# Hybrid attention and convolution layer with a top-4 expert mixture

A Trainium2 kernel in raw Bass, and a series of changes to it. Each change is traced through the code, then its result is given.

The kernel runs one layer step for 512 prompt tokens and 8 samples: projections, differential attention (paged for the samples), a 31-tap convolution, and a feed-forward stage with 32 experts and 4 picks per token. Each engine has its own program, and semaphores order them; on Pool and the Vector engine a `Chain` makes the engine wait for an instruction that it has just issued. After routing, Pool writes pair numbers into `slot_table`, reads the table back into `slots`, and the Vector engine derives `slot_tok` from it. For each block of 128 slots Pool gathers token rows into `xg`, the Tensor engine multiplies them with weights that `sp` streams in, and Pool scatters the results to `y_rows`. At the end `sp` loads `y_rows` and the residual rows `x2_rows` for the final sum.

## The inputs

The reference program's inputs, by name, type and shape:

~~~text
x_prompt: float32 [1, 512, 1024]
x_sample: float32 [8, 1, 1024]
cache_k: float32 [1, 320, 128, 4, 2, 64]
cache_v: float32 [1, 320, 128, 4, 128]
state_conv: float32 [1, 8, 30, 512]
page_table: int32 [8, 32]
norm1_w: float32 [1, 1024]
w_in: float32 [1, 1024, 2560]
q_norm_w: float32 [1, 64]
k_norm_w: float32 [1, 64]
lambda_q1: float32 [1, 64]
lambda_k1: float32 [1, 64]
lambda_q2: float32 [1, 64]
lambda_k2: float32 [1, 64]
subln_w: float32 [1, 128]
conv_w: float32 [1, 31, 512]
conv_b: float32 [1, 512]
conv_ln_g: float32 [1, 512]
conv_ln_b: float32 [1, 512]
w_out: float32 [1, 1024, 1024]
norm2_w: float32 [1, 1024]
router_w: float32 [1, 1024, 32]
router_b: float32 [1, 32]
w_gate_up: float32 [1, 32, 1024, 2048]
b_gate_up: float32 [1, 32, 2048]
w_down: float32 [1, 32, 1024, 1024]
b_down: float32 [1, 32, 1024]
~~~

## The kernel

This version passes the check below. Parts that the changes do not touch are left out, as marked.

~~~python
import math
import numpy as np
import concourse.bass as bass
from concourse import mybir
from contextlib import ExitStack
P = 128
D = 1024
KT = D // P
SEQ, NB = 512, 8
TOK = SEQ + NB
TILES = SEQ // P
H, C, QD, VD = 4, 2, 64, 128
HC = H * C
AW = H * VD
CH = 512
CT = CH // P
TAPS = 31
PAGES, PAGE = 32, 128
GP = 2
NG = PAGES // GP
RING = 4
IN_COLS = 2560
E, TOPK, F = 32, 4, 1024
PAIRS = TOK * TOPK
CAP = P
OVF = PAIRS // CAP
BLOCKS = E + OVF
TCOLS = BLOCKS + 1
UNUSED = 1 << 20
LIMIT, ALPHA = 7.0, 1.702
EPS = 1e-6
NEG = -1e30
SM_SCALE = QD ** -0.5
LAM_INIT = 0.8 - 0.6 * math.exp(0.0)
class Chain:
    def __init__(self, eng, sem, base=0):
        self.eng, self.sem, self.base, self.n = eng, sem, base, 0
    def link(self, ins):
        self.n += 1
        ins.then_inc(self.sem, 1)
        self.eng.wait_ge(self.sem, self.base + self.n)
def hybrid_step(nc, x_prompt, x_sample, cache_k, cache_v, state_conv, page_table, norm1_w, w_in,
# ... lines 43 to 46 left out
                h2_rows, x2_rows, y_rows, q_rows, s_new_rows, slot_table):
    fp32, bf16, i32, u32 = mybir.dt.float32, mybir.dt.bfloat16, mybir.dt.int32, mybir.dt.uint32
    ACT = mybir.ActivationFunctionType
    ALU = mybir.AluOpType
    X = mybir.AxisListType.X
    ctx = ExitStack()
    with ctx:
        def sb(name, shape, dt=fp32):
            return ctx.enter_context(nc.sbuf_tensor(name, shape, dt))
        def sem(name):
            return ctx.enter_context(nc.semaphore(name))
        SLOT = 4096
# ... lines 59 to 71 left out
        a_T = rot[:, SEQ:2 * SEQ]
        v_tok = sb("v_tok", [P, TILES, AW])
        u_tok = sb("u_tok", [P, CH])
        q_T = sb("q_T", [P, H, SEQ])
        k_T = sb("k_T", [P, H, SEQ])
        u_T = sb("u_T", [P, CT, TAPS - 1 + SEQ])
        mix = sb("mix", [P, 2 * H * TOK])
        mix_T = mix[:, :].rearrange("p (k n) -> p k n", k=2 * H)
        sext = mix[:, H * TOK:H * TOK + CT * NB * TAPS].rearrange("p (c b j) -> p c b j", c=CT, b=NB)
        norm_b = sb("norm_b", [P, D])
        q_b = sb("q_b", [P, 2, AW])
# ... lines 83 to 121 left out
        iota_o = sb("iota_o", [P, OVF + 1])
        pages_sb = sb("pages_sb", [1, NB * PAGES], i32)
        route = q_T[:, 2:4, :].rearrange("p a n -> p (a n)")
        onehot = route[:, 0:640].rearrange("p (t k e) -> p t k e", t=TILES + 1, k=TOPK)
# ... lines 126 to 130 left out
        gsum = k_T[:, 0, 480:480 + E]
        cnt = k_T[:, 0, 384:480].rearrange("p (a e) -> p a e", e=E)
        r_b = sb("r_b", [P, E])
        iota_e = sb("iota_e", [P, E])
        logit = sb("logit", [P, E])
        top8 = sb("top8", [P, 8])
        idx8 = sb("idx8", [P, 8], u32)
        idxf = sb("idxf", [P, 8])
        gates = sb("gates", [P, TILES + 1, TOPK])
        rankk = sb("rankk", [P, TILES + 1, TOPK])
        PS = [ctx.enter_context(nc.psum_tensor(f"bank{i}", [P, 512], fp32)) for i in range(8)]
        A, T, U, O, M, S7 = PS[0:2], PS[2:4], PS[4], PS[5], PS[6], PS[7]
        bd = q_T[0:E, 0:2, :].rearrange("p a n -> p (a n)")
        g_act = q_T[:, 0, :]
        u_act = q_T[:, 1, :]
        s_act = q_T[:, 2, :]
        act_tok = q_T[:, 3, :]
        act_T = k_T[:, 0:2, :].rearrange("p a (b n) -> p (a b) n", n=P)
        y_sb = k_T[:, 2:4, :].rearrange("p a n -> p (a n)")
        xg = h_tok
        hg_T = h_T
        b_stage = mix[0:96, 0:2 * F]
        b_split = u_T[:, :, :].rearrange("p a n -> p (a n)")[:, 0:F].bitcast(bf16)
        sel = v_tok[:, 0, 0:P // 2].bitcast(bf16)
        pick3 = v_tok[:, 0, 64:64 + E // 2].bitcast(bf16)
        slots = v_tok[:, 1, 0:TCOLS].bitcast(i32)
        slot_tok = v_tok[:, 1, 64:64 + TCOLS].bitcast(i32)
        g_idx = v_tok[:, 1, 128:129].bitcast(i32)
        y_idx = v_tok[:, 1, 129:130].bitcast(i32)
        fill_i = v_tok[:, 1, 130:130 + TCOLS].bitcast(i32)
        e_tab = v_tok[0:1, 1, 192:192 + TCOLS].bitcast(i32)
        n_ovf = v_tok[0:1, 1, 250:251].bitcast(i32)
        addr = v_tok[:, 2, 0:20].bitcast(i32)
        pair_id = v_tok[:, 2, 32:52].bitcast(i32)
        tA = v_tok[:, 3, 0:64]
        tB = v_tok[:, 3, 64:128]
        tC = v_tok[:, 3, 128:192]
        big = y_sb[:, 0:(TILES + 1) * TOPK * E].rearrange("p (t e) -> p t e", e=E)
        out_rows = [wts[:, n * 8192:n * 8192 + 5 * D] for n in range(2)]
        ORDER = [("P", 0), ("C", 0)] + [(kind, s) for s in range(1, TILES + 1) for kind in "PQ"] + \
                [(kind, s) for s in range(1, TILES + 1) for kind in "LWR"] + \
                [("O", 0), ("L", 0), ("W", 0), ("R", 0)]
        USES = {"P": (5, 5, 1), "C": (0, 4, 0), "Q": (8, 5, 0), "L": (0, 0, 0), "W": (2, 0, 0), "R": (2, 2, 1),
                "O": (0, 0, 0)}
        TAIL = [1, 2, 3, 4, 0]
        base, a, t, h = {}, 0, 0, 0
        for part in ORDER:
            base[part] = (a, t, h)
            da, dt_, dh = USES[part[0]]
            if part == ("P", 0):
                dt_ = 3
            a, t, h = a + da, t + dt_, h + dh
        def rows_of(s):
            return NB if s == 0 else P
        def tail_no(s):
            return TAIL.index(s)
        x_rows = [x_sample[:, 0, :]] + [x_prompt[0, n * P:(n + 1) * P, :] for n in range(TILES)]
        row0 = [SEQ] + [n * P for n in range(TILES)]
        v_rows = [conv_tmp[0:NB, :]] + [v_tok[:, n, :] for n in range(TILES)]
        kc = cache_k[0].rearrange("n p h c d -> n p (h c d)")
        vc = cache_v[0].rearrange("n p h d -> n p (h d)")
        new_k_rows = [new_k_s[0, :, 0].rearrange("b h c d -> b (h c d)")] + \
                     [new_k_p[0, 0, n * P:(n + 1) * P].rearrange("b h c d -> b (h c d)") for n in range(TILES)]
        new_v_rows = [new_v_s[0, :, 0].rearrange("b h d -> b (h d)")] + \
                     [new_v_p[0, 0, n * P:(n + 1) * P].rearrange("b h d -> b (h d)") for n in range(TILES)]
# ... lines 196 to 217 left out
        (mean_done, zc_done, zsq_done, var_done, vr_done, zn_done, ez_done, mix_done, x2_done, h2_out,
         logits_done, logit_read, gexp_done, gexp_ask, gate_done, rank_done, rank_read, gT_done, gT_copied,
         bd_in, rw_in, x2_out) = [sem(n) for n in (
             "mean_done", "zc_done", "zsq_done", "var_done", "vr_done", "zn_done", "ez_done", "mix_done",
             "x2_done", "h2_out", "logits_done", "logit_read", "gexp_done", "gexp_ask", "gate_done",
             "rank_done", "rank_read", "gT_done", "gT_copied", "bd_in", "rw_in", "x2_out")]
        (ot_done, otsq_done, otss_done, otr_done) = [sem(n) for n in ("ot_done", "otsq_done", "otss_done",
                                                                      "otr_done")]
        (counts_done, addr_done, table_zeroed, table_written, table_in, meta_out, meta_in, bias_in,
         bias_split, fill_done, idx_done, gathered, y_scattered, pair_done) = [sem(n) for n in (
             "counts_done", "addr_done", "table_zeroed", "table_written", "table_in", "meta_out", "meta_in",
             "bias_in", "bias_split", "fill_done", "idx_done", "gathered", "y_scattered", "pair_done")]
        (xt_full, xt_copied, gu_full, gclip_done, sig_done, act_done, at_full, at_copied, y_full, y_copied,
         sel_done) = [sem(n) for n in ("xt_full", "xt_copied", "gu_full", "gclip_done", "sig_done",
# ... lines 232 to 235 left out
        def after(eng, s, value):
            if isinstance(value, int) and value <= 0:
                return
            eng.wait_ge(s, value)
        def t_view(bank, n):
            return bank[:, :].rearrange("p (i n) -> p i n", n=P)[:, :, 0:n]
        H_PARTS = [p for p in ORDER if USES[p[0]][2]]
        def after_h_tok_read(eng, part):
            no = base[part][2]
            if no:
                k = base[H_PARTS[no - 1]][1] + 1
                eng.wait_ge(t_full[k % 2], k // 2 + 1)
                if H_PARTS[no - 1][0] == "R":
                    eng.wait_ge(h2_out, 16 * (tail_no(H_PARTS[no - 1][1]) + 1))
        def after_h_T_read(eng, part):
            no = base[part][2]
            if no:
                kind, s = H_PARTS[no - 1]
                if kind == "P":
                    k = base[(kind, s)][0] + 4
                    eng.wait_ge(a_full[k % 2], k // 2 + 1)
                else:
                    eng.wait_ge(logits_done, tail_no(s) + 1)
        def filled(full, k):
            return full[k % 2], k // 2 + 1
        SLOTS_OF_STEP = [2 if g % 4 == 3 else 1 for g in range(NG)]
        V_OF_STEP = {3: (0, 1), 4: (2, 3), 5: (4, 5), **{g: (g,) for g in range(6, NG)}}
        def run_with_samples(step, mixer):
            for b in range(-1, NB):
                for g in range(NG):
                    step(b, g)
                    for _ in range(SLOTS_OF_STEP[g]):
                        next(mixer, None)
            for _ in mixer:
                pass
        w_slot = [wts[:, n * SLOT:(n + 1) * SLOT] for n in range(6)]
        CHUNK_SLOT = [2, 3, 4, 5, 0, 1]
# ... lines 273 to 275 left out
        def _(sp):
# ... lines 277 to 281 left out
            def load_pages(ring, full, cache, used, first_page, r, need):
                if need is not None:
                    sp.wait_ge(used, need)
                for p in range(GP):
                    page = sp.value_load(pages_sb[0:1, bass.ds(first_page + p, 1)],
                                         min_val=0, max_val=cache.shape[0] - 1)
                    sp.dma_start(ring[:, r, p, :],
                                 cache[bass.ds(page, 1)].rearrange("a p n -> (a p) n")).then_inc(full[r], 16)
            def load_q(b, even):
                sp.dma_start(q_b[:, 0 if even else 1, :],
                             q_rows[bass.ds(b, 1), :].rearrange("a n -> (a n)").partition_broadcast(P)
                             ).then_inc(qb_in, 16)
            def load_k(b, four, r, first=False):
                g = four * RING + r
                load_pages(k_ring, k_full, kc, kred_done, b * PAGES + g * GP, r,
                           None if first else b * NG + (g + 1 - RING))
            def load_v(b, four, r, first=False):
                g = four * RING + r
                load_pages(v_ring, v_full, vc, pv_done, b * PAGES + g * GP, r,
                           None if first else b * NG + (g + 1 - RING))
            def step(b, first=False, last=False):
                for half in range(2):
                    if first and half == 0:
# ... lines 305 to 317 left out
            load_q(0, True)
            load_q(1, False)
            for r in range(RING):
                load_k(0, 0, r, True)
# ... lines 322 to 332 left out
            def load_chunk(c, e):
                if c < 4:
                    half, kq = c // 2, c % 2
                    for part in range(2):
                        n0 = part * F + half * 512
                        src = w_gate_up[0][bass.ds(e, 1), kq * 512:(kq + 1) * 512, n0:n0 + 512].rearrange(
                            "a (k p) n -> (a p) k n", p=P)
                        sp.dma_start(gu_chunk[c][:, :, part, :], src).then_inc(w_full[c], 16)
                else:
                    q = c - 4
                    src = w_down[0][bass.ds(e, 1), q * 512:(q + 1) * 512, :].rearrange(
                        "a (k p) n -> (a p) k n", p=P)
                    sp.dma_start(dn_chunk[q], src).then_inc(w_full[c], 16)
            k, n = filled(a_full, base[("P", TILES)][0] + 4)
            sp.wait_ge(k, n)
            for c in range(3):
                load_chunk(c, 0)
            sp.wait_ge(kred_done, NB * NG)
            load_chunk(3, 0)
            k, n = filled(a_full, base[("W", 0)][0] + 1)
            sp.wait_ge(k, n)
            for c in range(4, 6):
                load_chunk(c, 0)
            with sp.Fori(1, E) as i:
                for c in range(6):
                    sp.wait_ge(w_used[c], i)
                    load_chunk(c, i)
            sp.wait_ge(meta_out, 1)
            n = sp.value_load(n_ovf[0:1, 0:1], min_val=0, max_val=OVF)
            with sp.Fori(0, OVF) as j:
                with sp.If(j < n):
                    e = sp.value_load(e_tab[0:1, bass.ds(j + E, 1)], min_val=0, max_val=E - 1)
                    for c in range(6):
                        sp.wait_ge(w_used[c], j + E)
                        load_chunk(c, e)
            sp.wait_ge(y_scattered, (n + E) * 16)
            sp.wait_ge(w_used[5], n + E)
            sp.wait_ge(x2_out, 16 * (TILES + 1))
            for u, s in enumerate(TAIL):
                m, b = rows_of(s), u % 2
                if u >= 2:
                    sp.wait_ge(y_stored[b], 16 * (u // 2))
                r = row0[s]
                sp.dma_start(out_rows[b][0:m, 0:TOPK * D],
                             y_rows[r * TOPK:(r + m) * TOPK, :].rearrange("(p k) n -> p (k n)", k=TOPK)
                             ).then_inc(y_loaded[b], 16)
                sp.dma_start(out_rows[b][0:m, TOPK * D:], x2_rows[r:r + m, :]).then_inc(y_loaded[b], 16)
            for u, s in enumerate(TAIL):
                m, b = rows_of(s), u % 2
                sp.wait_ge(y_stored[b], 16 * (u // 2 + 1))
        @block.gpsimd
        def _(pool):
            V = Chain(pool, pool_step)
            V.link(nc.gpsimd.memset(ident[:, :], 0.0))
            V.link(pool.affine_select(out=ident[:, :], in_=ident[:, :], compare_op=ALU.not_equal, fill=1.0,
                                      base=0, pattern=[[-1, P]], channel_multiplier=1))
            V.link(nc.gpsimd.memset(ones[:, :], 1.0))
            V.link(pool.affine_select(out=upper[:, :], in_=ones[:, :], compare_op=ALU.is_gt, fill=0.0,
                                      base=0, pattern=[[1, P]], channel_multiplier=-1))
            V.link(nc.gpsimd.memset(cmask[:, :], 0.0))
            V.link(pool.affine_select(out=cmask[:, :], in_=cmask[:, :], compare_op=ALU.is_ge, fill=NEG,
                                      base=0, pattern=[[-1, P]], channel_multiplier=1))
            V.link(nc.gpsimd.memset(eps_c[:, :], EPS))
            V.link(nc.gpsimd.memset(u_T[:, :, 0:TAPS - 1], 0.0))
            V.link(nc.gpsimd.memset(sc[:, :, PAGES, :], NEG))
            V.link(nc.gpsimd.memset(e_pad[:, :, :], 0.0))
            V.link(pool.iota(iota_e[:, :], [[1, E]], base=0, channel_multiplier=0,
                             allow_small_or_imprecise_dtypes=True))
            V.link(nc.gpsimd.memset(cmap[:, :, :], 0.0))
            for c in range(C):
                V.link(pool.affine_select(out=cmap[:, c, :], in_=cmap[:, c, :], compare_op=ALU.not_equal,
# ... lines 404 to 406 left out
            for s in range(1, TILES + 1):
# ... lines 408 to 410 left out
                    pool.wait_ge(sample_conv_done, 1)
                    pool.wait_ge(sample_rows_out, 64)
                r = row0[s]
                z = mix_T[:, H:2 * H, r:r + P]
                for ct in range(CT):
                    V.link(nc.gpsimd.tensor_scalar(z[:, ct, :], u_T[:, ct, r:r + P], w_T[:, ct, 0:1],
                                                   vec_T[:, ct:ct + 1], ALU.mult, ALU.add))
                for j in range(1, TAPS):
                    w = w_T[:, :, j:j + 1].to_broadcast([P, CT, P])
                    V.link(nc.gpsimd.tensor_tensor(conv_tmpv, u_T[:, :, r + j:r + j + P], w, ALU.mult))
                    last = nc.gpsimd.tensor_tensor(z, z, conv_tmpv, ALU.add)
                    if j < TAPS - 1:
                        V.link(last)
                last.then_inc(conv_done, 1)
                pool.wait_ge(conv_done, s)
            k, n = filled(t_full, base[("Q", TILES)][1] + 4)
            pool.wait_ge(k, n)
            pool.wait_ge(v_out, 16 * TILES)
            V.link(pool.iota(fill_i, [[0, TCOLS]], base=UNUSED, channel_multiplier=TOPK))
            pool.dma_start(slot_table.rearrange("(p c) o -> p (c o)", c=TCOLS), fill_i).then_inc(table_zeroed, 16)
            V.link(pool.iota(pair_id.rearrange("p (t k) -> p t k", k=TOPK), [[TOPK * P, TILES + 1], [1, TOPK]],
                             base=0, channel_multiplier=TOPK))
            pool.wait_ge(table_zeroed, 16)
            pool.wait_ge(addr_done, 1)
            for u, s in enumerate(TAIL):
                m = rows_of(s)
                for kk in range(TOPK):
                    col = u * TOPK + kk
                    pool.indirect_dma_start(slot_table[:, :], bass.IndirectOffsetOnAxis(addr[0:m, col:col + 1], 0),
                                            pair_id[0:m, col:col + 1], None).then_inc(table_written, 16)
            pool.wait_ge(table_written, 16 * (TILES + 1) * TOPK)
            pool.dma_start(slots, slot_table.rearrange("(p c) o -> p (c o)", c=TCOLS)).then_inc(table_in, 16)
            bound, rows_0 = pool.alloc_register("bound"), pool.alloc_register("rows_0")
            pool.reg_mov(rows_0, 0)
            def gather(i, first):
                if not first:
                    pool.wait_ge(xt_full, i * 2)
                pool.wait_ge(idx_done, 1)
                V.link(nc.gpsimd.tensor_copy(g_idx, slot_tok[:, bass.ds(i, 1)]))
                pool.reg_add(bound, rows_0, TOK - 1)
                pool.indirect_dma_start(xg[:, :], None, h2_rows[:, :], bass.IndirectOffsetOnAxis(g_idx, 0),
                                        bounds_check=bound, oob_is_err=False).then_inc(gathered, 16)
            def scatter(i, first):
                pool.wait_ge(y_copied, i + 1)
                if not first:
                    pool.wait_ge(y_scattered, i * 16)
                pool.wait_ge(table_in, 16)
                V.link(nc.gpsimd.tensor_copy(y_idx, slots[:, bass.ds(i, 1)]))
                pool.reg_add(bound, rows_0, PAIRS - 1)
                pool.indirect_dma_start(y_rows[:, :], bass.IndirectOffsetOnAxis(y_idx, 0), y_sb, None,
                                        bounds_check=bound, oob_is_err=False).then_inc(y_scattered, 16)
            pool.wait_ge(idx_done, 1)
            pool.wait_ge(h2_out, 16 * (TILES + 1))
            k, n = filled(t_full, base[("R", 0)][1] + 1)
            pool.wait_ge(k, n)
            gather(0, True)
            V.base, V.n = V.n, 0
            gather(1, False)
            scatter(0, True)
            start = V.base + V.n
            with pool.Fori(1, E) as i:
                V.base, V.n = i * 2 + (start - 2), 0
                gather(i + 1, False)
                scatter(i, False)
            pool.wait_ge(meta_out, 1)
            n = pool.value_load(n_ovf[0:1, 0:1], min_val=0, max_val=OVF)
            with pool.Fori(0, OVF) as j:
                with pool.If(j < n):
                    V.base, V.n = j * 2 + (start + 2 * (E - 1)), 0
                    gather(j + (E + 1), False)
                    scatter(j + E, False)
        @block.scalar
        def _(act):
            V = Chain(act, act_step)
            act.dma_start(pages_sb[:, :], page_table.rearrange("b n -> (b n)").rearrange("(a n) -> a n", a=1)
                          ).then_inc(pages_in, 16)
            for i, vec in enumerate((lambda_q1, lambda_k1, lambda_q2, lambda_k2)):
                act.dma_start(lam4[:, i, :], vec[0].partition_broadcast(P)).then_inc(lam_in, 16)
            n_in = [0]
            def small(dst, src):
                n_in[0] += 16
                act.dma_start(dst, src).then_inc(setup_in, 16)
            small(vecs[0:4, :], conv_b[0].rearrange("(c p) -> c p", p=P))
# ... lines 494 to 499 left out
            small(rope[:, 1:, :, :], rope_table[0:SEQ].rearrange("(t p) a n -> p t a n", p=P))
            small(rope[0:NB, 0, :, :], rope_table[SEQ:TOK])
            small(wqk[:, 0, :], q_norm_w[0].partition_broadcast(P))
            small(wqk[:, 1, :], k_norm_w[0].partition_broadcast(P))
# ... lines 504 to 509 left out
            def rstd(out, tmp, ss, scale, signal):
                V.link(nc.scalar.activation(tmp, ss, ACT.Ln, bias=eps_c[0:ss.shape[0], :], scale=scale))
                nc.scalar.activation(out, tmp, ACT.Exp, scale=-0.5).then_inc(signal, 1)
            def normalise(part, src, n):
                after_h_tok_read(act, part)
                V.link(nc.scalar.activation(h_tok[0:n, :], src[0:n, :], ACT.Square, accum_out=stn[0:n, 0:1]))
                rstd(stn[0:n, 2:3], stn[0:n, 1:2], stn[0:n, 0:1], 1.0 / D, rstd_done)
            def copy_t(k, dst, src, scale=1.0):
                act.wait_ge(*filled(t_full, k))
                nc.scalar.activation(dst, src, ACT.Copy, scale=scale).then_inc(t_free[k % 2], 1)
            def copy_h(part, n):
                t0 = base[part][1]
                after_h_T_read(act, part)
                for q in range(2):
                    copy_t(t0 + q, h_T[:, 4 * q:4 * q + 4, 0:n], t_view(T[(t0 + q) % 2], n))
# ... lines 525 to 627 left out
            def part_l(s):
                u, n, r = tail_no(s), rows_of(s), row0[s]
                z = mix_T[:, H:2 * H, r:r + n]
                if u:
                    act.wait_ge(x2_out, 16 * u)
                act.dma_start(x2[0:n, :], x_rows[s]).then_inc(xw_loaded, 16)
                if u == 0:
# ... lines 635 to 652 left out
            def part_w(s):
                yield from [None] * 4
            def part_r(s):
# ... lines 656 to 670 left out
                for c in range(2):
                    act.wait_ge(*filled(a_free, a0 + c))
                act.dma_start(x2_rows[r:r + n, :], x2[0:n, :]).then_inc(x2_out, 16)
                yield
            def sample_step(b, g):
                if b >= 0 and g == 2:
                    act.wait_ge(sub_done, b + 1)
                    after(act, u_all, b)
                    after(act, es_done, b)
                    nc.scalar.activation(ex[:, :, :], sc[:, b % 2, :, :], ACT.Exp, scale=SM_SCALE
                                         ).then_inc(exp_done, 1)
# ... lines 682 to 696 left out
            XB = [PS[6], PS[2]]
            AB = [PS[6], PS[7]]
            def copy_x(i, q):
                act.wait_ge(xt_full, i * 2 + (q + 1))
                nc.scalar.activation(hg_T[:, 4 * q:4 * q + 4, :], t_view(XB[q], P), ACT.Copy
                                     ).then_inc(xt_copied, 1)
# ... lines 703 to 732 left out
        def _(pe):
            def fill_a(k):
                after(pe, a_free[k % 2], k // 2)
            def fill_t(k):
                after(pe, t_free[k % 2], k // 2)
            def transposes(k, src, n, count, cols=P):
                fill_t(k)
                for i in range(count):
                    m = pe.transpose(T[k % 2][0:cols, i * P:i * P + n], src[0:n, i * cols:(i + 1) * cols],
                                     ident[0:n, 0:n])
                m.then_inc(t_full[k % 2], 1)
            def transpose_h(part, n):
                t0, hn = base[part][1], base[part][2]
                pe.wait_ge(h_done, hn + 1)
                for q in range(2):
                    transposes(t0 + q, h_tok[:, 4 * q * P:(4 * q + 4) * P], n, 4)
# ... lines 749 to 795 left out
            def values(s, h):
                t = s - 1
                k = base[("Q", s)][1] + h
                pe.wait_ge(t_free[k % 2], k // 2 + 1)
                if h == 0:
                    after(pe, on_done, t)
                for kb in range(t + 1):
                    m = nc.tensor.matmul(O[:, h * VD:(h + 1) * VD], a_T[:, kb * P:(kb + 1) * P],
                                         v_tok[:, kb, h * VD:(h + 1) * VD], start=(kb == 0), stop=(kb == t))
                m.then_inc(o_full, 1)
            def part_q(s):
# ... lines 807 to 869 left out
            def part_r(s):
# ... lines 871 to 886 left out
                for v in range(u):
                    nc.tensor.matmul(M[0:n, 288:288 + E], ones[:, 0:n], chosen[:, v, :], start=(v == 0),
                                     stop=False)
                nc.tensor.matmul(M[0:n, 288:288 + E], upper[0:n, 0:n], chosen[0:n, u, :], start=(u == 0),
                                 stop=True).then_inc(rank_done, 1)
                pe.transpose(M[0:E, 320:320 + n], gsum[0:n, :], ident[0:n, 0:n]).then_inc(gT_done, 1)
                yield
                pe.wait_ge(gT_copied, u + 1)
# ... lines 895 to 902 left out
            def sample_out(b):
                pe.wait_ge(us_done, b + 1)
                nc.tensor.matmul(S7[:, 256 + 4 * b:260 + 4 * b], us[:, :], coef[:, :], start=True, stop=True
                                 ).then_inc(ot_done, 1)
            def sample_step(b, g):
# ... lines 908 to 922 left out
                for gg in V_OF_STEP.get(g, ()):
# ... lines 924 to 928 left out
                    for p in range(GP):
                        page = gg * GP + p
                        for h in range(H):
                            m = nc.tensor.matmul(U[32 * h:32 * h + C, 0:VD], ex[:, page, C * h:C * h + C],
                                                 v_ring[:, gg % RING, p, h * VD:(h + 1) * VD],
                                                 start=(page == 0), stop=False)
                    m.then_inc(pv_done, 1)
                if g == NG - 1:
                    pe.wait_ge(vn_in, 16 * (b + 1))
                    for h in range(H):
                        m = nc.tensor.matmul(U[32 * h:32 * h + C, 0:VD], ex[0:1, PAGES, C * h:C * h + C],
                                             v_new[0:1, h * VD:(h + 1) * VD], start=False, stop=True)
                    m.then_inc(u_all, 1)
            pe.wait_ge(pool_consts, 1)
# ... lines 943 to 959 left out
            G = [[PS[0], PS[1]], [PS[2], PS[3]]]
            Y = [PS[4], PS[5]]
            XB = [PS[6], PS[2]]
            AB = [PS[6], PS[7]]
            def transpose_x(i):
                pe.wait_ge(gathered, i * 16 + 16)
                for q in range(2):
                    for k in range(4):
                        m = pe.transpose(XB[q][:, k * P:(k + 1) * P], xg[:, (4 * q + k) * P:(4 * q + k + 1) * P],
                                         ident[:, :])
                    m.then_inc(xt_full, 1)
            def gate_up(i, half):
# ... lines 972 to 976 left out
                for part, bank in enumerate((g, u)):
                    nc.tensor.matmul(bank[:, :], sel[0:96, :], b_split[0:96, part * F + half * 512:
                                                                      part * F + half * 512 + 512],
                                     start=True, stop=False)
                for kq in range(2):
                    c = 2 * half + kq
                    pe.wait_ge(w_full[c], i * 32 + 32)
                    for k in range(4):
                        for part, bank in enumerate((g, u)):
                            m = nc.tensor.matmul(bank[:, :], hg_T[:, 4 * kq + k, :], gu_chunk[c][:, k, part, :],
                                                 start=False, stop=(kq == 1 and k == 3))
                    m.then_inc(w_used[c], 1)
            def down(i, half):
                c = 4 + half
                pe.wait_ge(at_copied, i * 2 + (half + 1))
                pe.wait_ge(w_full[c], i * 16 + 16)
                if half == 0:
                    after(pe, y_copied, i)
                for k in range(4):
                    for n in range(2):
                        m = nc.tensor.matmul(Y[n][:, :], act_T[:, 4 * half + k, :],
                                             dn_chunk[half][:, k, n * 512:(n + 1) * 512],
                                             start=(half == 0 and k == 0), stop=(half == 1 and k == 3))
                m.then_inc(w_used[c], 1)
            def transpose_act(i, half):
                pe.wait_ge(act_done, i * 2 + (half + 1))
                for k in range(4):
                    m = pe.transpose(AB[half][:, k * P:(k + 1) * P], act_tok[:, k * P:(k + 1) * P], ident[:, :])
                m.then_inc(at_full, 1)
            def expert_block(i):
                gate_up(i, 0)
                gate_up(i, 1)
                transpose_act(i, 0)
                down(i, 0)
                transpose_act(i, 1)
                transpose_x(i + 1)
                down(i, 1)
# ... lines 1014 to 1023 left out
        def _(dve):
            V = Chain(dve, dve_step)
            def add(out, a, b, op=ALU.add):
                return nc.vector.tensor_tensor(out, a, b, op)
            def mul(out, a, b):
                return nc.vector.tensor_tensor(out, a, b, ALU.mult)
            def total(out, src):
                return nc.vector.tensor_reduce(out, src, X, ALU.add)
# ... lines 1032 to 1045 left out
            def scale_rows(part, src, n):
                hn = base[part][2]
                dve.wait_ge(rstd_done, hn + 1)
                nc.vector.scalar_tensor_tensor(h_tok[0:n, :], src[0:n, :], stn[0:n, 2:3], norm_b[0:n, :],
                                               ALU.mult, ALU.mult).then_inc(h_done, 1)
# ... lines 1051 to 1171 left out
            def part_w(s):
                u, n, a0 = tail_no(s), rows_of(s), base[("W", s)][0]
                for c in range(2):
                    yield
                    k = a0 + c
                    dve.wait_ge(*filled(a_full, k))
                    if c == 0:
                        dve.wait_ge(xw_loaded, 16 * (u + 1))
                    cols = slice(c * 512, (c + 1) * 512)
                    add(x2[0:n, cols], x2[0:n, cols], A[k % 2][0:n, :]).then_inc(a_free[k % 2], 1)
                    yield
            def part_r(s):
                u, n, (a0, t0, hn) = tail_no(s), rows_of(s), base[("R", s)]
                if u == 0:
                    dve.wait_ge(norm2_in, 16)
                    V.link(nc.vector.memset(onehot[:, :, :, :], 0.0))
                    V.link(nc.vector.memset(rankk[:, :, :], 0.0))
                scale_rows(("R", s), x2, n)
                yield
                yield
                dve.wait_ge(logits_done, u + 1)
                add(logit[0:n, :], M[0:n, 256:256 + E], r_b[0:n, :]).then_inc(logit_read, 1)
                dve.wait_ge(logit_read, u + 1)
                V.link(nc.vector.max(top8[0:n, :], logit[0:n, :]))
                V.link(nc.vector.max_index(idx8[0:n, :], top8[0:n, :], logit[0:n, :]))
                V.link(nc.vector.tensor_copy(idxf[0:n, :], idx8[0:n, :]))
                nc.vector.tensor_scalar(str_[0:n, 0:1], top8[0:n, 0:1], -1.0, None, ALU.mult).then_inc(gexp_ask, 1)
                yield
                dve.wait_ge(gexp_done, u + 1)
                V.link(nc.vector.reciprocal(str_[0:n, 2:3], str_[0:n, 1:2]))
                V.link(nc.vector.tensor_scalar(gates[0:n, u, :], str_[0:n, 4:8], str_[0:n, 2:3], None, ALU.mult))
                for k in range(TOPK):
                    V.link(nc.vector.tensor_scalar(onehot[0:n, u, k, :], iota_e[0:n, :], idxf[0:n, k:k + 1], None,
                                                   ALU.is_equal))
                V.link(total(chosen[0:n, u, :], onehot[0:n, u, :, :].rearrange("p k e -> p e k")))
                V.link(mul(gtmp[0:n, :, :], onehot[0:n, u, :, :],
                           gates[0:n, u, :].unsqueeze(2).to_broadcast([n, TOPK, E])))
                total(gsum[0:n, :], gtmp[0:n, :, :].rearrange("p k e -> p e k")).then_inc(gate_done, 1)
                yield
                dve.wait_ge(rank_done, u + 1)
                dve.wait_ge(gate_done, u + 1)
                dve.wait_ge(gT_done, u + 1)
                V.link(mul(gtmp[0:n, :, :], onehot[0:n, u, :, :],
                           M[0:n, 288:288 + E].unsqueeze(1).to_broadcast([n, TOPK, E])))
                V.link(total(rankk[0:n, u, :], gtmp[0:n, :, :]))
                nc.vector.tensor_copy(g_T[:, 0:n], M[0:E, 320:320 + n]).then_inc(gT_copied, 1)
                yield
                for c in range(2):
                    k = a0 + c
                    dve.wait_ge(*filled(a_full, k))
                    cols = slice(c * 512, (c + 1) * 512)
                    add(x2[0:n, cols], x2[0:n, cols], A[k % 2][0:n, :]).then_inc(a_free[k % 2], 1)
                yield
            def sample_step(b, g):
                kb = b + 1
                if kb < NB:
                    r = g % RING
                    if g == 0:
                        dve.wait_ge(qb_in, 32 if kb == 0 else 16 * (kb + 1))
                        if kb == 0:
                            dve.wait_ge(sn_in, 16)
                        V.link(nc.vector.tensor_copy(sc[0:1, kb % 2, PAGES, :], s_new[0:1, kb * HC:(kb + 1) * HC]))
                    dve.wait_ge(k_full[r], 16 * GP * (4 * kb + g // RING + 1))
                    V.link(mul(k_ring[:, r, :, :], k_ring[:, r, :, :],
                               q_b[:, kb % 2, :].unsqueeze(1).to_broadcast([P, GP, AW])))
                    total(sc[:, kb % 2, GP * g:GP * (g + 1), :],
                          k_ring[:, r, :, :].rearrange("p g (h d) -> p g h d", d=QD)).then_inc(kred_done, 1)
                    if g == NG - 1:
                        dve.wait_ge(kred_done, NG * (kb + 1))
                        if kb:
                            dve.wait_ge(small_pe, 3 * (kb - 1) + 1)
                        nc.vector.tensor_reduce(pmax[:, :], sc[:, kb % 2, :, :].rearrange("p g e -> p e g"), X,
                                                ALU.max).then_inc(pm_done, 1)
                if b >= 0 and g == 0:
                    dve.wait_ge(small_pe, 3 * b + 1)
                    V.link(nc.vector.reduce_max(mx[:, :], S7[0:HC, 0:P], X))
                    nc.vector.tensor_scalar(dg[:, :], ident[0:HC, 0:HC], mx[:, :], None, ALU.mult
                                            ).then_inc(gm_ready, 1)
# ... lines 1250 to 1269 left out
            def copy_u(b):
                dve.wait_ge(u_all, b + 1)
                nc.vector.tensor_copy(us[:, :], U[:, 0:VD]).then_inc(us_done, 1)
# ... lines 1273 to 1280 left out
            mul(ot_sq[:, :], ot[:, :], ot[:, :]).then_inc(otss_done, 1)
            V.link(nc.vector.tensor_copy(mix_T[:, H:2 * H, SEQ:TOK], zs[:, :, :]))
            dve.wait_ge(otr_done, 1)
            V.link(mul(ot[:, :], ot[:, :], sto[:, 0:H * NB]))
            nc.vector.tensor_scalar(mix_T[:, 0:H, SEQ:TOK], ot[:, :].rearrange("p (b h) -> p h b", h=H),
                                    sub_w[:, :], None, ALU.mult).then_inc(sample_conv_done, 1)
            for kind, s in ORDER[-3:]:
# ... lines 1288 to 1292 left out
            V.link(nc.vector.tensor_scalar(c1, c0, float(CAP), None, ALU.is_gt))
            for m in range(2, -(-TOK // CAP)):
                V.link(nc.vector.scalar_tensor_tensor(c1, c0, float(m * CAP), c1, ALU.is_gt, ALU.add))
            V.link(nc.vector.tensor_tensor_scan(c2, ones[:, 0:E], c1, 0.0, ALU.mult, ALU.add))
# ... lines 1297 to 1306 left out
            V.link(nc.vector.tensor_copy(ad[:, 3, :], ad[:, 2, :]))
            for m in range(2, -(-TOK // CAP)):
                V.link(nc.vector.scalar_tensor_tensor(ad[:, 2, :], rk, float(m * CAP), ad[:, 2, :],
                                                      ALU.is_ge, ALU.add))
# ... lines 1311 to 1340 left out
            def select(i):
                e = dve.value_load(e_tab[0:1, bass.ds(i, 1)], min_val=0, max_val=E - 1)
                nc.vector.tensor_copy(sel[0:96, :], pick3[0:96, bass.ds(e, 1)].to_broadcast([96, P])
                                      ).then_inc(sel_done, 1)
            select(0)
            dve.wait_ge(table_in, 16)
            nc.vector.tensor_scalar(slot_tok, slots, 2, None, ALU.logical_shift_right).then_inc(idx_done, 1)
            def expert_block(i):
                for half in range(2):
# ... lines 1350 to 1361 left out
                dve.wait_ge(w_used[5], i + 1)
                after(dve, y_scattered, i * 16)
                V.link(nc.vector.tensor_copy(y_sb[:, 0:512], PS[4][:, :]))
                nc.vector.tensor_copy(y_sb[:, 512:], PS[5][:, :]).then_inc(y_copied, 1)
# ... lines 1366 to 1385 left out
_INS = ["x_prompt", "x_sample", "cache_k", "cache_v", "state_conv", "page_table", "norm1_w", "w_in", "q_norm_w",
        "k_norm_w", "lambda_q1", "lambda_k1", "lambda_q2", "lambda_k2", "subln_w", "conv_w", "conv_b", "conv_ln_g",
        "conv_ln_b", "w_out", "norm2_w", "router_w", "router_b", "w_gate_up", "b_gate_up", "w_down", "b_down"]
_OUTS = [(1, 512, 1024), (8, 1, 1024), (1, 1, 512, 4, 2, 64), (1, 1, 512, 4, 128), (1, 1, 30, 512),
         (1, 8, 1, 4, 2, 64), (1, 8, 1, 4, 128), (1, 8, 30, 512)]
def _rope_table():
    half = QD // 2
    inv = np.power(np.float32(10000.0), -np.arange(half, dtype=np.float32) / np.float32(half)).astype(np.float32)
    pos = np.concatenate([np.arange(SEQ), np.full(NB, PAGES * PAGE)]).astype(np.float32)
    ang = (pos[:, None] * inv[None, :]).astype(np.float32)
    return np.stack([np.cos(ang), np.sin(ang)], axis=1).astype(np.float32)
def kernel(**inputs):
# ... lines 1398 to 1400 left out
    from concourse.bass_utils import run_bass_kernel_spmd as _run
    nc = _bacc.Bacc("TRN2", target_bir_lowering=False, num_devices=1)
    arrays, args = {}, []
    for name in _INS:
        a = _np.ascontiguousarray(inputs[name])
        arrays[f"in_{name}"] = a
        args.append(nc.dram_tensor(f"in_{name}", a.shape, _mybir.dt.from_np(a.dtype), kind="ExternalInput").ap())
    table = _rope_table()
    arrays["rope_table"] = table
    fp32, i32 = _mybir.dt.float32, _mybir.dt.int32
    args.append(nc.dram_tensor("rope_table", table.shape, fp32, kind="ExternalInput").ap())
    for i, shape in enumerate(_OUTS):
        args.append(nc.dram_tensor(f"out_{i}", shape, fp32, kind="ExternalOutput").ap())
    for name, shape, dt in (("h2_rows", (TOK, D), fp32), ("x2_rows", (TOK, D), fp32), ("y_rows", (PAIRS, D), fp32),
                            ("q_rows", (NB, AW), fp32), ("s_new_rows", (NB, HC), fp32),
                            ("slot_table", (P * TCOLS, 1), i32)):
        args.append(nc.dram_tensor(name, shape, dt, kind="Internal").ap())
    hybrid_step(nc, *args)
# ... lines 1419 to 1421 left out
~~~

## The check

Each version is built for the chip and then run in the instruction-level simulator with its race detector on. The run must end, and the outputs must be finite and agree with the reference within bounds. A version can fail by a data race (a PSUM bank conflict among them), a semaphore race, a deadlock, NaN or inf, wrong values, a read of memory that it has not written, or a refusal by the build. The simulator fills memory that was never written with NaN and refuses most reads of bytes that still belong to an earlier tile.

## Change 1, to the kernel above

~~~diff
--- before.py
+++ after.py
@@ -454,11 +454,9 @@
                 pool.wait_ge(y_copied, i + 1)
                 if not first:
                     pool.wait_ge(y_scattered, i * 16)
-                pool.wait_ge(table_in, 16)
                 V.link(nc.gpsimd.tensor_copy(y_idx, slots[:, bass.ds(i, 1)]))
-                pool.reg_add(bound, rows_0, PAIRS - 1)
                 pool.indirect_dma_start(y_rows[:, :], bass.IndirectOffsetOnAxis(y_idx, 0), y_sb, None,
-                                        bounds_check=bound, oob_is_err=False).then_inc(y_scattered, 16)
+                                        bounds_check=PAIRS - 1, oob_is_err=False).then_inc(y_scattered, 16)
             pool.wait_ge(idx_done, 1)
             pool.wait_ge(h2_out, 16 * (TILES + 1))
             k, n = filled(t_full, base[("R", 0)][1] + 1)
~~~

In `scatter`, the change drops the `table_in` wait and the `reg_add` into `bound`, and passes `PAIRS - 1` directly as `bounds_check`. Two things are to be checked: whether every read of `slots` in `scatter` is ordered after the DMA counted on `table_in`, and whether the `y_rows` DMA gets its bound and still starts only after the linked copy into `y_idx`, inside the loops too.

`slots` is filled by one `pool.dma_start` that adds 16 to `table_in`. The Vector engine runs `dve.wait_ge(table_in, 16)`, computes `slot_tok` from `slots` and raises `idx_done` to 1. Pool runs `pool.wait_ge(idx_done, 1)` before `gather(0, True)`, and `scatter(0, True)` stands behind two gathers on the same sequencer. Every copy out of `slots` therefore follows the full 16 on `table_in`, by way of `idx_done`.

`PAIRS - 1` is 520 * 4 - 1 = 2079, the last row of `y_rows`, and it is the same on every trip. An unused slot holds `UNUSED` (1 << 20) plus 4 per partition, so it stays above the bound and its row is skipped. `gather` still sets `bound` to `TOK - 1` right before its own DMA.

The removed `reg_add` was not a link. A trip still links two copies, and `V.base` is `i * 2 + (start - 2)`. At `i` = 1 the waits are for `start` + 1 and `start` + 2, so the scatter DMA is issued only after the copy into `y_idx` has completed.

Verdict: it passes the check.

Result: the version passed the check.

## Change 2, on top of change 1

~~~diff
--- before.py
+++ after.py
@@ -160,6 +160,7 @@
         fill_i = v_tok[:, 1, 130:130 + TCOLS].bitcast(i32)
         e_tab = v_tok[0:1, 1, 192:192 + TCOLS].bitcast(i32)
         n_ovf = v_tok[0:1, 1, 250:251].bitcast(i32)
+        carrier = [v_tok[0:1, 1, 252:253], v_tok[0:1, 1, 253:254]]
         addr = v_tok[:, 2, 0:20].bitcast(i32)
         pair_id = v_tok[:, 2, 32:52].bitcast(i32)
         tA = v_tok[:, 3, 0:64]
@@ -367,7 +368,6 @@
                         load_chunk(c, e)
             sp.wait_ge(y_scattered, (n + E) * 16)
             sp.wait_ge(w_used[5], n + E)
-            sp.wait_ge(x2_out, 16 * (TILES + 1))
             for u, s in enumerate(TAIL):
                 m, b = rows_of(s), u % 2
                 if u >= 2:
@@ -440,23 +440,22 @@
                                             pair_id[0:m, col:col + 1], None).then_inc(table_written, 16)
             pool.wait_ge(table_written, 16 * (TILES + 1) * TOPK)
             pool.dma_start(slots, slot_table.rearrange("(p c) o -> p (c o)", c=TCOLS)).then_inc(table_in, 16)
-            bound, rows_0 = pool.alloc_register("bound"), pool.alloc_register("rows_0")
-            pool.reg_mov(rows_0, 0)
+            last_row, last_pair = pool.to_reg(TOK - 1), pool.to_reg(PAIRS - 1)
             def gather(i, first):
                 if not first:
                     pool.wait_ge(xt_full, i * 2)
-                pool.wait_ge(idx_done, 1)
                 V.link(nc.gpsimd.tensor_copy(g_idx, slot_tok[:, bass.ds(i, 1)]))
-                pool.reg_add(bound, rows_0, TOK - 1)
+                nc.gpsimd.memset(carrier[0], 0.0)
                 pool.indirect_dma_start(xg[:, :], None, h2_rows[:, :], bass.IndirectOffsetOnAxis(g_idx, 0),
-                                        bounds_check=bound, oob_is_err=False).then_inc(gathered, 16)
+                                        bounds_check=last_row, oob_is_err=False).then_inc(gathered, 16)
             def scatter(i, first):
                 pool.wait_ge(y_copied, i + 1)
                 if not first:
                     pool.wait_ge(y_scattered, i * 16)
                 V.link(nc.gpsimd.tensor_copy(y_idx, slots[:, bass.ds(i, 1)]))
+                nc.gpsimd.memset(carrier[1], 0.0)
                 pool.indirect_dma_start(y_rows[:, :], bass.IndirectOffsetOnAxis(y_idx, 0), y_sb, None,
-                                        bounds_check=PAIRS - 1, oob_is_err=False).then_inc(y_scattered, 16)
+                                        bounds_check=last_pair, oob_is_err=False).then_inc(y_scattered, 16)
             pool.wait_ge(idx_done, 1)
             pool.wait_ge(h2_out, 16 * (TILES + 1))
             k, n = filled(t_full, base[("R", 0)][1] + 1)
~~~

The change loads both bounds once through `to_reg`, puts a `memset` of a `carrier` word before the indirect DMA in `gather` and in `scatter`, and drops the `idx_done` wait in `gather` and the `x2_out` wait on `sp`. Two things are to be checked: whether the unlinked `memset` writes touch only bytes that nothing else uses, and whether the last `x2_rows` store is complete before `sp` loads those rows.

With `TCOLS` = 49, row 1 of `v_tok` holds `slots` in words 0 to 48, `slot_tok` in 64 to 112, `g_idx` in 128, `y_idx` in 129, `fill_i` in 130 to 178, `e_tab` in 192 to 240 and `n_ovf` in 250. The two `carrier` words are 252 and 253, on partition 0 only. They overlap none of these, and a linked copy stands between any two writes of one word. The `memset` writes do no harm. The `pool.wait_ge(idx_done, 1)` ahead of `gather(0, True)` still covers the one dropped inside `gather`.

In `part_r` the Scalar engine's queue stores `x2_rows` once per entry of `TAIL`, each adding 16 to `x2_out`: five stores, 80 in all. `part_l` waits for `16 * u`, with `u` at most 4, so for 64. The removed line asked for `16 * (TILES + 1)` = 80.

What `sp` still waits for ahead of the loop over `TAIL`, `y_scattered` and `w_used[5]`, counts Pool's scatters and the Tensor engine's work. The step of `x2_out` from 64 to 80 is left unobserved when the program ends, a semaphore race.

Verdict: it fails with a semaphore race.

Result: the version failed with a semaphore race.

~~~text
SemaphoreRace: The program ends on core 0 but no engine of the core is ordered after these semaphore increments. Wait for each on core 0 before the program ends (a plain Pool drain also waits for Pool's own DMAs):
  semaphore $204 x2_out: Activation (I-4698) (incremented it to 80)
~~~

## Change 3, to the kernel above

~~~diff
--- before.py
+++ after.py
@@ -160,6 +160,7 @@
         fill_i = v_tok[:, 1, 130:130 + TCOLS].bitcast(i32)
         e_tab = v_tok[0:1, 1, 192:192 + TCOLS].bitcast(i32)
         n_ovf = v_tok[0:1, 1, 250:251].bitcast(i32)
+        carrier = [v_tok[0:1, 1, n:n + 1].bitcast(i32) for n in (252, 253)]
         addr = v_tok[:, 2, 0:20].bitcast(i32)
         pair_id = v_tok[:, 2, 32:52].bitcast(i32)
         tA = v_tok[:, 3, 0:64]
@@ -440,25 +441,23 @@
                                             pair_id[0:m, col:col + 1], None).then_inc(table_written, 16)
             pool.wait_ge(table_written, 16 * (TILES + 1) * TOPK)
             pool.dma_start(slots, slot_table.rearrange("(p c) o -> p (c o)", c=TCOLS)).then_inc(table_in, 16)
-            bound, rows_0 = pool.alloc_register("bound"), pool.alloc_register("rows_0")
-            pool.reg_mov(rows_0, 0)
+            last_row, last_pair = pool.to_reg(TOK - 1), pool.to_reg(PAIRS - 1)
             def gather(i, first):
                 if not first:
                     pool.wait_ge(xt_full, i * 2)
                 pool.wait_ge(idx_done, 1)
                 V.link(nc.gpsimd.tensor_copy(g_idx, slot_tok[:, bass.ds(i, 1)]))
-                pool.reg_add(bound, rows_0, TOK - 1)
+                pool.wait_ge(table_in, 16)
                 pool.indirect_dma_start(xg[:, :], None, h2_rows[:, :], bass.IndirectOffsetOnAxis(g_idx, 0),
-                                        bounds_check=bound, oob_is_err=False).then_inc(gathered, 16)
+                                        bounds_check=last_row, oob_is_err=False).then_inc(gathered, 16)
             def scatter(i, first):
                 pool.wait_ge(y_copied, i + 1)
                 if not first:
                     pool.wait_ge(y_scattered, i * 16)
-                pool.wait_ge(table_in, 16)
                 V.link(nc.gpsimd.tensor_copy(y_idx, slots[:, bass.ds(i, 1)]))
-                pool.reg_add(bound, rows_0, PAIRS - 1)
+                nc.gpsimd.tensor_copy(carrier[1], y_idx[0:1, :])
                 pool.indirect_dma_start(y_rows[:, :], bass.IndirectOffsetOnAxis(y_idx, 0), y_sb, None,
-                                        bounds_check=bound, oob_is_err=False).then_inc(y_scattered, 16)
+                                        bounds_check=last_pair, oob_is_err=False).then_inc(y_scattered, 16)
             pool.wait_ge(idx_done, 1)
             pool.wait_ge(h2_out, 16 * (TILES + 1))
             k, n = filled(t_full, base[("R", 0)][1] + 1)
~~~

The change loads both bounds once through `to_reg`, moves the `table_in` wait from `scatter` to `gather`, and copies `y_idx[0:1, :]` into `carrier[1]` before each scatter DMA. Two things are to be checked: whether `last_row` and `last_pair` hold their values throughout the `Fori` and `If` bodies, and whether the unlinked copy is ordered against the writes of `y_idx` around it.

`last_row` and `last_pair` are made by `pool.to_reg` ahead of `gather(0, True)`, outside every `Fori` and `If`. They are two separate registers, one per kind of DMA, holding 519 and 2079. The shared `bound`, rewritten before each DMA, is gone along with its `reg_add` lines, so the bodies only read these values.

In `scatter` the copy into `y_idx` is linked, so the copy to `carrier[1]` reads finished data. It writes word 253, apart from `y_idx` in word 129, and the DMA beside it only reads `y_idx`. The next write of `y_idx` belongs to the next `scatter`, and a `gather` stands between two scatters everywhere: after `scatter(0, True)`, in each `Fori` trip and in the `If` body.

That `gather` links its copy into `g_idx`. The Trainium skill's "GPSIMD Engine Reference" says that a core takes up an instruction after its share of the one before, and that completion needs all eight cores. Waiting for the `g_idx` copy thus covers the earlier `carrier[1]` copy. The moved `table_in` wait loses nothing, since `idx_done` already follows `table_in`.

Verdict: it passes the check.

Result: the version passed the check.

## Change 4, on top of change 3

~~~diff
--- before.py
+++ after.py
@@ -160,7 +160,7 @@
         fill_i = v_tok[:, 1, 130:130 + TCOLS].bitcast(i32)
         e_tab = v_tok[0:1, 1, 192:192 + TCOLS].bitcast(i32)
         n_ovf = v_tok[0:1, 1, 250:251].bitcast(i32)
-        carrier = [v_tok[0:1, 1, n:n + 1].bitcast(i32) for n in (252, 253)]
+        carrier = [v_tok[0:1, 1, 252:253], v_tok[0:1, 1, 253:254]]
         addr = v_tok[:, 2, 0:20].bitcast(i32)
         pair_id = v_tok[:, 2, 32:52].bitcast(i32)
         tA = v_tok[:, 3, 0:64]
@@ -445,9 +445,8 @@
             def gather(i, first):
                 if not first:
                     pool.wait_ge(xt_full, i * 2)
-                pool.wait_ge(idx_done, 1)
                 V.link(nc.gpsimd.tensor_copy(g_idx, slot_tok[:, bass.ds(i, 1)]))
-                pool.wait_ge(table_in, 16)
+                nc.gpsimd.memset(carrier[0], 0.0)
                 pool.indirect_dma_start(xg[:, :], None, h2_rows[:, :], bass.IndirectOffsetOnAxis(g_idx, 0),
                                         bounds_check=last_row, oob_is_err=False).then_inc(gathered, 16)
             def scatter(i, first):
@@ -455,7 +454,7 @@
                 if not first:
                     pool.wait_ge(y_scattered, i * 16)
                 V.link(nc.gpsimd.tensor_copy(y_idx, slots[:, bass.ds(i, 1)]))
-                nc.gpsimd.tensor_copy(carrier[1], y_idx[0:1, :])
+                nc.gpsimd.memset(carrier[1], 0.0)
                 pool.indirect_dma_start(y_rows[:, :], bass.IndirectOffsetOnAxis(y_idx, 0), y_sb, None,
                                         bounds_check=last_pair, oob_is_err=False).then_inc(y_scattered, 16)
             pool.wait_ge(idx_done, 1)
~~~

The change makes `carrier` two fp32 words, writes one by `memset` before the indirect DMA in `gather` and in `scatter`, and drops the `idx_done` and `table_in` waits inside `gather`. Two things are to be checked: whether the `idx_done` wait before the first `gather` orders all reads of `slot_tok` and `slots` after their writes, and whether the unlinked `memset` writes touch only bytes that nothing else uses.

`slots` is written by one DMA counted on `table_in`, and `slot_tok` by one Vector instruction that stands behind `dve.wait_ge(table_in, 16)` and then raises `idx_done` to 1. Pool passes `pool.wait_ge(idx_done, 1)` before `gather(0, True)`. All gathers and scatters follow on that sequencer, and the value never has to rise again. One wait therefore orders every read of both tables, and the two waits dropped from `gather` repeated it.

The `memset` writes go to words 252 and 253 of row 1 on partition 0. The nearest neighbours are `n_ovf` in word 250 and `e_tab`, which ends at word 240; `g_idx` and `y_idx`, which the DMAs read, are words 128 and 129.

Each `memset` stands behind the wait of a linked copy, and between two writes of `carrier[0]` the next `gather` links another copy over all 128 partitions. Core 0 reaches its share of that copy only after the earlier `memset`, so the copy's increment covers it. The same holds for `carrier[1]` through the links of `gather` and `scatter`.

Verdict: it passes the check.

Result: the version passed the check.

## Change 5, on top of change 3

~~~diff
--- before.py
+++ after.py
@@ -445,17 +445,17 @@
             def gather(i, first):
                 if not first:
                     pool.wait_ge(xt_full, i * 2)
-                pool.wait_ge(idx_done, 1)
                 V.link(nc.gpsimd.tensor_copy(g_idx, slot_tok[:, bass.ds(i, 1)]))
-                pool.wait_ge(table_in, 16)
+                nc.gpsimd.tensor_copy(carrier[0], g_idx[0:1, :])
                 pool.indirect_dma_start(xg[:, :], None, h2_rows[:, :], bass.IndirectOffsetOnAxis(g_idx, 0),
                                         bounds_check=last_row, oob_is_err=False).then_inc(gathered, 16)
             def scatter(i, first):
                 pool.wait_ge(y_copied, i + 1)
                 if not first:
                     pool.wait_ge(y_scattered, i * 16)
+                pool.wait_ge(table_in, 16)
                 V.link(nc.gpsimd.tensor_copy(y_idx, slots[:, bass.ds(i, 1)]))
-                nc.gpsimd.tensor_copy(carrier[1], y_idx[0:1, :])
+                pool.wait_ge(table_in, 16)
                 pool.indirect_dma_start(y_rows[:, :], bass.IndirectOffsetOnAxis(y_idx, 0), y_sb, None,
                                         bounds_check=last_pair, oob_is_err=False).then_inc(y_scattered, 16)
             pool.wait_ge(idx_done, 1)
~~~

The change replaces both waits in `gather` by a copy of `g_idx[0:1, :]` into `carrier[0]`, and replaces the `carrier[1]` copy in `scatter` by `table_in` waits before and after the linked copy. Two things are to be checked: whether the `idx_done` wait before the first `gather` covers every read of `slot_tok`, and whether the unlinked `carrier[0]` copy is ordered against the writes of `g_idx`.

`pool.wait_ge(idx_done, 1)` stands before `gather(0, True)`, and `slot_tok` is written once, by the instruction that raises `idx_done`. Every later read of `slot_tok` on Pool is covered. The two `table_in` waits in `scatter` are met already.

In `gather(0, True)` the linked copy writes `g_idx` and is waited for. The copy to `carrier[0]` then reads `g_idx[0:1, :]` and carries no increment. The next data instructions are the gather DMA and, in `gather(1, False)`, the copy that writes `g_idx` again. In between stands `pool.wait_ge(xt_full, 2)`, which follows `gathered` and so the DMA; that DMA was issued without waiting for the `carrier[0]` copy.

Pool is thus ordered behind its linked copy but not behind the next one. No `scatter` link lies between these two gathers, so the write of `g_idx` races with the read: a data race in `v_tok`. On a chip both touch partition 0 through core 0, which takes its shares in turn by the Trainium skill's "GPSIMD Engine Reference"; only the check's rule is broken.

Verdict: it fails with a data race.

Result: the version failed with a data race.

~~~text
RaceCondition: Single-core race (core 0)
WRITE(v_tok) without proper synchronization with prior op READ(v_tok) which is Pool instruction #302, but this WRITE is only synchronized with Pool instructions through #301.
Prior Instruction I-3971 :  PL TensorCopy wait:S[pool_step]>=269 out=[dt.int32@v_tok_set+764:[[2048, 1], [1, 1]]] in=[dt.int32@v_tok_set+640:[[2048, 1], [1, 1]]] 
Current Instruction I-3974 :  PL TensorCopy wait:S[xt_full]>=2 out=[dt.int32@v_tok_set+640:[[2048, 128], [1, 1]]] in=[dt.int32@v_tok_set+577:[[2048, 128], [1, 1]]]  update:S[pool_step]++1
~~~

## Change 6, on top of change 4

~~~diff
--- before.py
+++ after.py
@@ -160,7 +160,6 @@
         fill_i = v_tok[:, 1, 130:130 + TCOLS].bitcast(i32)
         e_tab = v_tok[0:1, 1, 192:192 + TCOLS].bitcast(i32)
         n_ovf = v_tok[0:1, 1, 250:251].bitcast(i32)
-        carrier = [v_tok[0:1, 1, 252:253], v_tok[0:1, 1, 253:254]]
         addr = v_tok[:, 2, 0:20].bitcast(i32)
         pair_id = v_tok[:, 2, 32:52].bitcast(i32)
         tA = v_tok[:, 3, 0:64]
@@ -368,7 +367,6 @@
                         load_chunk(c, e)
             sp.wait_ge(y_scattered, (n + E) * 16)
             sp.wait_ge(w_used[5], n + E)
-            sp.wait_ge(x2_out, 16 * (TILES + 1))
             for u, s in enumerate(TAIL):
                 m, b = rows_of(s), u % 2
                 if u >= 2:
@@ -446,7 +444,6 @@
                 if not first:
                     pool.wait_ge(xt_full, i * 2)
                 V.link(nc.gpsimd.tensor_copy(g_idx, slot_tok[:, bass.ds(i, 1)]))
-                nc.gpsimd.memset(carrier[0], 0.0)
                 pool.indirect_dma_start(xg[:, :], None, h2_rows[:, :], bass.IndirectOffsetOnAxis(g_idx, 0),
                                         bounds_check=last_row, oob_is_err=False).then_inc(gathered, 16)
             def scatter(i, first):
@@ -454,7 +451,6 @@
                 if not first:
                     pool.wait_ge(y_scattered, i * 16)
                 V.link(nc.gpsimd.tensor_copy(y_idx, slots[:, bass.ds(i, 1)]))
-                nc.gpsimd.memset(carrier[1], 0.0)
                 pool.indirect_dma_start(y_rows[:, :], bass.IndirectOffsetOnAxis(y_idx, 0), y_sb, None,
                                         bounds_check=last_pair, oob_is_err=False).then_inc(y_scattered, 16)
             pool.wait_ge(idx_done, 1)
@@ -1212,6 +1208,7 @@
                 V.link(mul(gtmp[0:n, :, :], onehot[0:n, u, :, :],
                            M[0:n, 288:288 + E].unsqueeze(1).to_broadcast([n, TOPK, E])))
                 V.link(total(rankk[0:n, u, :], gtmp[0:n, :, :]))
+                dve.wait_ge(gT_done, u + 1)
                 nc.vector.tensor_copy(g_T[:, 0:n], M[0:E, 320:320 + n]).then_inc(gT_copied, 1)
                 yield
                 for c in range(2):
~~~

The change removes `carrier` and its `memset` writes, drops the `x2_out` wait on `sp`, and repeats the `gT_done` wait before the copy into `g_T`. Two things are to be checked: whether every `x2_rows` store is complete before `sp` loads those rows, and whether each indirect DMA still starts only after the linked copy into `g_idx` or `y_idx` has finished.

`part_r` on the Scalar engine issues `act.dma_start(x2_rows[r:r + n, :], x2[0:n, :]).then_inc(x2_out, 16)` once per entry of `TAIL`, five times, so `x2_out` ends at 80. The fifth store is for `s` = 0, rows 512 to 519. The wait in `part_l` asks for `16 * u` with `u` at most 4, which is 64. The removed `sp` line was the one asking for 80.

`sp` still waits for `y_scattered` and `w_used[5]`, which count Pool's scatters and the Tensor engine's matmuls. Neither counts the Scalar queue's store. The Trainium skill's "DMA: Bandwidth & Descriptors" says a DMA that reads what an earlier one wrote must wait on that one's completion semaphore.

Each indirect DMA in `gather` and `scatter` stands behind the wait of its own `V.link`, so without the `memset` lines `g_idx` and `y_idx` are still complete when it is issued. The repeated `gT_done` wait asks for a value already reached. The fault is the last step of `x2_out`, from 64 to 80: the program ends with it unobserved, a semaphore race.

Verdict: it fails with a semaphore race.

Result: the version failed with a semaphore race.

~~~text
SemaphoreRace: The program ends on core 0 but no engine of the core is ordered after these semaphore increments. Wait for each on core 0 before the program ends (a plain Pool drain also waits for Pool's own DMAs):
  semaphore $204 x2_out: Activation (I-4691) (incremented it to 80)
~~~
